# A change to a kernel

A Trainium2 kernel in Tile for eight cores. Each change is traced through the code before it is run; then its result is given, and at the end why.

## The inputs

From the reference program:

~~~python
D_MODEL = 2048
BATCH = 1
SEQ = 256
DEPTH = 1
HEAD_DIM = 128
MIX_WIDTH = D_MODEL
NSA_HEADS = MIX_WIDTH // 2 // HEAD_DIM
NSA_KV_GROUPS = 2
NSA_HPG = NSA_HEADS // NSA_KV_GROUPS
MOBA_HEADS = MIX_WIDTH // 2 // HEAD_DIM
CMP_LEN = 32
CMP_STRIDE = 16
CMP_HIDDEN = HEAD_DIM
SEL_LEN = 64
SEL_TOPK = 16
WINDOW = 512
MOBA_BLOCK = 256
MOBA_TOPK = 3
D_FF = 4 * D_MODEL
ROPE_THETA = 10000.0
EPS = 1e-6
NSA_Q_CHUNK = 64
MOBA_Q_CHUNK = 16
NSA_Q_W = NSA_HEADS * HEAD_DIM
NSA_KV_W = NSA_KV_GROUPS * HEAD_DIM
NSA_GATE_W = 3 * NSA_HEADS
MOBA_W = MOBA_HEADS * HEAD_DIM
IN_WIDTHS = (NSA_Q_W,) + (NSA_KV_W,) * 6 + (NSA_GATE_W, MOBA_W, MOBA_W, MOBA_W)
IN_COLS = sum(IN_WIDTHS)
kernel_name = 'hymba_nsa_moba_sandwich_adaln_block'
_drawn_inputs = setup_float32
def setup_float32(seed: int = 0) -> dict:
    key = jax.random.key(0)
    ks = jax.random.split(key, 18)
    nrm = lambda k, shape, s: jax.random.normal(k, shape, jnp.float32) * s
    L = DEPTH
    return {
        'x': nrm(ks[0], (BATCH, SEQ, D_MODEL), 1.0),
        'c': nrm(ks[1], (BATCH, D_MODEL), 1.0),
        'w_ada': nrm(ks[2], (L, D_MODEL, 6 * D_MODEL), 0.5 * D_MODEL ** -0.5),
        'b_ada': nrm(ks[3], (L, 6 * D_MODEL), 0.01),
        'pre_norm_mix': 1.0 + nrm(ks[4], (L, D_MODEL), 0.05),
        'post_norm_mix': 1.0 + nrm(ks[5], (L, D_MODEL), 0.05),
        'w_in': nrm(ks[6], (L, D_MODEL, IN_COLS), D_MODEL ** -0.5),
        'cmp_k_pos': nrm(ks[7], (L, CMP_LEN, HEAD_DIM), 0.1),
        'cmp_k_w1': nrm(ks[8], (L, CMP_LEN * HEAD_DIM, CMP_HIDDEN), (CMP_LEN * HEAD_DIM) ** -0.5),
        'cmp_k_w2': nrm(ks[9], (L, CMP_HIDDEN, HEAD_DIM), CMP_HIDDEN ** -0.5),
        'cmp_v_pos': nrm(ks[10], (L, CMP_LEN, HEAD_DIM), 0.1),
        'cmp_v_w1': nrm(ks[11], (L, CMP_LEN * HEAD_DIM, CMP_HIDDEN), (CMP_LEN * HEAD_DIM) ** -0.5),
        'cmp_v_w2': nrm(ks[12], (L, CMP_HIDDEN, HEAD_DIM), CMP_HIDDEN ** -0.5),
        'w_o': nrm(ks[13], (L, MIX_WIDTH, D_MODEL), MIX_WIDTH ** -0.5),
        'pre_norm_ffn': 1.0 + nrm(ks[14], (L, D_MODEL), 0.05),
        'post_norm_ffn': 1.0 + nrm(ks[15], (L, D_MODEL), 0.05),
        'w_up': nrm(ks[16], (L, D_MODEL, D_FF), D_MODEL ** -0.5),
        'w_down': nrm(ks[17], (L, D_FF, D_MODEL), D_FF ** -0.5),
    }
def setup_float32(seed=0):
    import zlib
    import numpy as np
    out = dict(_drawn_inputs(seed))
    spreads = {}
    factors = {'b_ada': 3.394,
     'pre_norm_mix': 4.004,
     'post_norm_mix': 3.463,
     'cmp_k_pos': 8.0,
     'cmp_v_pos': 9.184,
     'pre_norm_ffn': 3.57,
     'post_norm_ffn': 3.918}
    for name, (base, spread) in spreads.items():
        noise = np.random.default_rng([zlib.crc32(name.encode()), seed]).standard_normal(out[name].shape)
        drawn = base * np.exp(spread * noise) if base else spread * noise
        out[name] = __import__('jax').numpy.asarray(drawn.astype(out[name].dtype))
    for name, factor in factors.items():
        out[name] = (out[name] * factor).astype(out[name].dtype)
    return out
def setup_inputs():
    return {k: jnp.asarray(v).astype(jnp.bfloat16) for k, v in setup_float32(0).items()}
~~~

## The kernel

This version passes the check below. Parts that the changes do not touch are left out, as marked.

~~~python
import math
import ml_dtypes
import numpy as np
import concourse.bass as bass
from concourse import mybir
from concourse.libnrt import (
    TRN2_NUM_CORES_PER_NODE as NODE,
    PhysicalAddress,
    get_dma_mask_from_physical,
    logical_to_physical_core_id,
)
from concourse.kernels.custom_comms.operand import DstId, remote_transfer
BF = mybir.dt.bfloat16
# ... lines 14 to 18 left out
D = 2048
T = 256
DH = 128
EPS = 1e-6
NEG = -1e30
INV_RT_D = 1.0 / math.sqrt(D)
# ... lines 25 to 28 left out
def _routes(logical, node4, dsts, per):
    src = logical_to_physical_core_id(logical, node4, trn_type="TRN2")
# ... lines 31 to 33 left out
    for d, dst in sorted(cand, key=lambda c: get_dma_mask_from_physical(src, c[1]).bit_count()):
        free = get_dma_mask_from_physical(src, dst) & ~taken
# ... lines 36 to 40 left out
        out.append((d, DstId(rid=pa.rid, pnc=pa.pnc), mask))
    return out
def _tables():
# ... lines 44 to 48 left out
    sc = DH ** -0.5
    rope = np.concatenate([cos, sin], 1).astype(np.float32)
    role = np.zeros((2, 128, 6), np.float32)
    role[0] = [1, 0, sc, 0, 0, 1]
    role[1] = [0, 1, 1, 0, sc, 0]
    p = np.arange(128)
    ident = np.eye(128)
# ... lines 56 to 61 left out
    cb = np.concatenate([ident, mask, cm.reshape(128, 32), tok], 1).astype(ml_dtypes.bfloat16)
    bones = (p[:, None] // 8 == p[None, :] // 8).astype(np.float32)
    return rope, role, cb, bones
def kernel(tc, ins, outs):
# ... lines 66 to 70 left out
    dep = mybir.DependencyInfo(mybir.DependencyClass.Sync, mybir.DependencyReason.DATA)
    chain = []
    window = [3]
    held = []
    def load(dst, src, small=False):
        h = nc.sync.dma_start(out=dst, in_=src)
        if small:
            return h
        if len(chain) >= window[0]:
            tc.add_manual_dep(h.ins, chain[-window[0]].ins.name, dep, reason="load window")
        while held:
            tc.add_manual_dep(h.ins, held.pop().ins.name, dep, reason="an exchange goes first")
        chain.append(h)
        return h
    with (
        tc.sbuf_pool(name="w", bufs=1) as wp,
        tc.sbuf_pool(name="a", bufs=1) as ap,
        tc.sbuf_pool(name="tmp", bufs=2) as tp,
        tc.sbuf_pool(name="w8", bufs=12) as w8,
        tc.psum_pool(name="pm", bufs=3) as pm,
        tc.psum_pool(name="pss", bufs=3) as ps_s,
        tc.psum_pool(name="pst", bufs=2) as ps_t,
    ):
# ... lines 94 to 97 left out
        kvr = ap.tile([128, 6, 272], BF, name="kvr")
        qkr = ap.tile([128, 4, 256], BF, name="qkr")
        call = ap.tile([128, 8, 32], F32, name="call")
        orx = [[ap.tile([128, 1024], BF, name=f"orx{h}{q}") for q in range(2)] for h in range(2)]
        hrx = [ap.tile([128, 8, 16, 16], BF, name=f"hrx{h}") for h in range(2)]
        drx = [[ap.tile([128, n], BF, name=f"drx{h}{q}") for q, n in enumerate(w_)]
               for h, w_ in enumerate([[1024, 1024], [1024, 512, 512]])]
        frx = [ap.tile([128, 8, 256], BF, name=f"frx{h}") for h in range(2)]
        shared = [modall, modall2, modall3, modall4, kvr, qkr, call, *orx[0], *orx[1], *hrx, *drx[0], *drx[1], *frx]
# ... lines 107 to 113 left out
        def vload(dst, n, key):
            nc.sync.dma_start(out=dst[16 * n:16 * n + 16, :], in_=ins[key][0].rearrange("(k f) -> k f", k=16))
        vec1 = wp.tile([32, 128], BF, name="vec1")
        vec2 = wp.tile([48, 128], BF, name="vec2")
        x = w8.tile([128, 2, D], BF, name="w8")
        load(x[:, 0], ins["x"][0, 0:128, :])
# ... lines 120 to 123 left out
        load(x[:, 1], ins["x"][0, 128:256, :])
        ident = cb[:, 0:128]
# ... lines 126 to 132 left out
        nc.sync.dma_start(out=brow[:], in_=ins["b_ada"][0:1, :].rearrange("o (j c) -> o j c", j=6)[:, :, bass.ds(pid * 256, 256)])
        wada = {}
        def load_ada(j):
            wada[j] = w8.tile([128, 16, 256], BF, name="w8")
            v = ins["w_ada"][0, :, bass.ds(pid * 256 + 2048 * j, 256)].rearrange("(k p) c -> p k c", p=128)
            for q in range(2):
# ... lines 139 to 149 stand in the diff
        hT = w8.tile([128, 16, T], BF, name="w8")
        load_in(0, 0)
        wu, wd = [], []
        wuv = ins["w_up"][0].rearrange("(k p) c -> p k c", p=128)
        wdv = ins["w_down"][0].rearrange("(k p) c -> p k c", p=128)
        def load_up(n):
            m, q = divmod(n, 2)
            if q == 0:
                wu.append(w8.tile([128, 16, 256], BF, name="w8"))
            load(wu[m][:, 8 * q:8 * q + 8], wuv[:, 8 * q:8 * q + 8, 256 * m:256 * m + 256])
        def load_down():
            n = len(wd)
            w = w8.tile([128, 8, 512], BF, name="w8")
            wd.append(w)
# ... lines 164 to 168 left out
        ):
# ... lines 170 to 182 left out
            def inv_sqrt(dst, src):
                lg = tp.tile([128, 1], F32, name="lg")
                nc.scalar.activation(lg[:], src, AF.Ln, bias=eps[:])
                nc.scalar.activation(dst, lg[:], AF.Exp, scale=-0.5)
            def gather(dst, src):
                sem = next(sems)
                inc = cc.remote_dma_broadcast_einops(dst, src, remote_sem=sem, repeat="R p f -> S p R f")
                cc.wait_inc(sem, inc, acquire=[dst])
            def alltoall(dst, src):
                sem = next(sems)
                inc = cc.remote_dma_broadcast_einops(dst, src, remote_sem=sem, rearrange="R (S t) f -> S (R t) f",
# ... lines 194 to 199 left out
            for q in range(2):
                sqx = tp.tile([128, D], BF, name="osrc")
                nc.scalar.activation(sqx[:], x[:, q], AF.Square, scale=INV_RT_D, accum_out=ss[:, q:q + 1])
                inv_sqrt(rstd[:, q:q + 1], ss[:, q:q + 1])
                nc.vector.tensor_scalar(diag[:, q], ident, rstd[:, q:q + 1], None, op0=ALU.mult)
            pv = ps_t.tile([128, 32], BF, name="pt")
            nc.tensor.transpose(pv[:], vec1[:], ident[0:32, 0:32])
            px = {}
            for q in range(2):
                for g in range(2):
                    px[q, g] = (ps_s.tile([128, 8, 128], BF, name="sc") if q and g else pm.tile([128, 8, 128], BF, name="mm"))
                    for k in range(8):
                        nc.tensor.transpose(px[q, g][:, k], x[:, q, 1024 * g + 128 * k:1024 * g + 128 * k + 128], ident)
# ... lines 213 to 216 left out
            nc.scalar.activation(ec[:], vt[:, 0:16], AF.Exp, scale=-1.0)
            nc.vector.tensor_scalar(ec[:], ec[:], 1.0, None, op0=ALU.add)
            nc.vector.reciprocal(ec[:], ec[:])
            sil = ap.tile([128, 16], BF, name="sil")
            nc.vector.tensor_mul(sil[:], ec[:], vt[:, 0:16])
            for q in range(2):
                pb_ = ps_t.tile([128, 128], F32, name="pt")
                nc.tensor.matmul(pb_[:], lhsT=ones[:], rhs=diag[:, q], start=True, stop=True)
                nc.scalar.copy(rstdB[:, q], pb_[:])
# ... lines 226 to 231 stand in the diff
                    for i in range(2):
                        c = 2 * n + i
                        nc.tensor.matmul(pa[:, c:c + 1], lhsT=brow[0:1, j, 128 * i:128 * i + 128],
                                         rhs=one[0:1, 0:1], start=True, stop=False)
                        for k in range(16):
                            nc.tensor.matmul(pa[:, c:c + 1], lhsT=wada[j][:, k, 128 * i:128 * i + 128],
                                             rhs=sil[:, k:k + 1], start=False, stop=(k == 15))
                return nc.scalar.copy(ms, pa[:, 0:2 * len(js)])
# ... lines 240 to 245 stand in the diff
            load(rope[:], rope_d[:, :])
            role = wp.tile([128, 6], F32, name="role")
            load(role[:], role_d[bass.ds(par, 1), :, :].rearrange("o p c -> p (o c)"), small=True)
# ... lines 249 to 258 stand in the diff
            for k in range(16):
                a_, b_ = am[:, k // 2, k % 2:k % 2 + 1], modall[:, k // 2, k % 2:k % 2 + 1]
                if k % 3 == 1:
                    nc.scalar.activation(hT[:, k], xsT[k // 8][:, k % 8], AF.Identity, scale=a_, bias=b_)
                else:
                    nc.vector.tensor_scalar(hT[:, k], xsT[k // 8][:, k % 8], a_, b_, op0=ALU.mult, op1=ALU.add)
            rtab = []
            for s in range(3):
                rt = wp.tile([128, 2, 256], F32, name=f"rtab{s}")
                nc.gpsimd.tensor_scalar(rt[:, 0], rope[:, 0:256], role[:, 2 * s:2 * s + 1], role[:, 2 * s + 1:2 * s + 2],
# ... lines 269 to 278 stand in the diff
                        nc.tensor.matmul(pc[:], lhsT=wc[s][:, k, 128 * i:128 * i + 128], rhs=hT[:, k],
                                         start=(k == 0), stop=(k == 15))
                    half = tp.tile([128, 256], F32, name="half")
                    nc.scalar.copy(half[0:64], pc[64:128])
                    nc.scalar.copy(half[64:128], pc[0:64])
                    t1 = tp.tile([128, 256], F32, name="t1")
# ... lines 285 to 290 stand in the diff
                if sent:
                    slot, counts, src = sent[0]
                    if counts[r]:
                        cc.wait_inc(slot, counts[r], acquire_for_writing=[src], block_collective=True)
            def arms():
                for arm in tc.SwitchCoreId([ENG.Pool], n=4 * NODE):
# ... lines 297 to 299 left out
            def send(s):
                y = ys[s]
                sem, mine = next(sems), next(sems)
                for arm, r in arms():
                    if s == 0:
                        if r < 6:
                            cc.remote_dma_fused([
                                remote_transfer(dst_ids=[did], dma_engine_mask=m, remote_sem=sem.sem,
                                                src=y[:, d // 4], dst=kvr[:, r, 0:256])
                                for d, did, m in _routes(arm.logical, arm.node_id_4 & 1, list(range(8)), 2)], local_sem=mine)
                    else:
                        slot = (r & 1) + 2 * (s - 1)
                        cc.remote_dma_fused([
                            remote_transfer(dst_ids=[did], dma_engine_mask=m, remote_sem=sem.sem,
                                            src=y[:, d & 1], dst=qkr[:, slot])
                            for d, did, m in _routes(arm.logical, arm.node_id_4 & 1, [r & 6, r | 1], 8)], local_sem=mine)
                sent[:] = [(mine, [16 if s or r < 6 else 0 for r in range(8)], y[:])]
                cc.wait_inc(sem, 12 if s == 0 else 16, acquire=[kvr[:] if s == 0 else qkr[:, 2 * s - 2:2 * s]],
                            expected_ns=2000)
            held.append(project(0))
            send(0)
            cw1 = wp.tile([128, 2, 8, 128], BF, name="cw1")
            cw2 = wp.tile([128, 2, 128], BF, name="cw2")
# ... lines 323 to 332 stand in the diff
                for q in range(2):
                    nc.tensor.transpose(pvt[:, q], srcv[:, 128 * q:128 * q + 128], ident)
                nc.scalar.copy(V[b][:], pvt[:])
            qn, qm = qkr[:, 3], qkr[:, 0]
            keys = [kvr[:, 2], kvr[:, 4], qkr[:, 1]]
            kc = ap.tile([128, 16], BF, name="kc")
            vc = ap.tile([16, 128], BF, name="vc")
            nm = [ap.tile([128, 4], F32, name=f"nm{h}") for h in range(2)]
            sm = [ap.tile([128, 4], F32, name=f"sm{h}") for h in range(2)]
            nm3 = ap.tile([128, 2], F32, name="nm3")
            sm3 = ap.tile([128, 2], F32, name="sm3")
            place, P, PT = {}, {}, {}
# ... lines 345 to 348 left out
            def score(h, b, where):
                w = 128 * (h + 1)
                qs = slice(128 * h, 128 * h + 128)
                place[h, b] = where
                if b < 3:
                    nc.tensor.matmul(where, lhsT=(qm if b == 2 else qn)[:, qs], rhs=keys[b][:, 0:w], start=True, stop=False)
                    nc.tensor.matmul(where[:, w - 128:w], lhsT=ident, rhs=cmask, start=False, stop=True)
                else:
                    nc.tensor.matmul(where, lhsT=qn[:, qs], rhs=kc[:], start=True, stop=False)
                    nc.tensor.matmul(where, lhsT=ident, rhs=kmask[:, h], start=False, stop=True)
            def lows(dst, src):
                nc.vector.tensor_reduce(dst, src, AX.X, ALU.max, negate=True)
            def power(h, b):
                if b < 3:
                    n_, s_ = nm[h][:, b:b + 1], sm[h][:, b:b + 1]
                else:
                    n_, s_ = nm3[:, h:h + 1], sm3[:, h:h + 1]
                nc.scalar.activation(P[h, b][:], place[h, b], AF.Exp, bias=n_, accum_out=s_)
            def weigh(h, b):
                p_ = P[h, b][:]
                if b == 2:
                    nc.vector.tensor_scalar(p_, p_, sm[h][:, 2:3], None, op0=ALU.mult)
                elif b == 3:
                    nc.vector.tensor_scalar(p_, p_, sm3[:, h:h + 1], gt[:, h, 0:1], op0=ALU.mult, op1=ALU.mult)
                else:
                    nc.vector.tensor_scalar(p_, p_, sm[h][:, b:b + 1], gt[:, h, b + 1:b + 2], op0=ALU.mult, op1=ALU.mult)
            def flip(h, b):
                pT = ps_t.tile([128, h + 1, 128], BF, name="pt")
                if b == 3:
                    nc.tensor.transpose(pT[0:16, 0], P[h, b][:], ident)
                    nc.vector.tensor_copy(PT[h, b][0:16, 0], pT[0:16, 0])
                    return
                for k in range(h + 1):
                    nc.tensor.transpose(pT[:, k], P[h, b][:, 128 * k:128 * k + 128], ident)
                if b == 0:
                    nc.scalar.copy(PT[h, b][:], pT[:])
                else:
                    nc.vector.tensor_copy(PT[h, b][:], pT[:])
            def mix(h):
                pn = ps_t.tile([128, 2, 128], F32, name="pt")
                for k in range(h + 1):
                    nc.tensor.matmul(pn[:, 1], lhsT=V[2][:, k], rhs=PT[h, 2][:, k], start=(k == 0), stop=(k == h))
                for b in range(2):
                    for k in range(h + 1):
                        nc.tensor.matmul(pn[:, 0], lhsT=V[b][:, k], rhs=PT[h, b][:, k], start=(b == 0 and k == 0), stop=False)
                nc.tensor.matmul(pn[:, 0], lhsT=vc[:], rhs=PT[h, 3][0:16, 0], start=False, stop=True)
                oT = ap.tile([128, 2, 128], BF, name=f"oT{h}")
                nc.vector.tensor_copy(oT[:], pn[:])
                return oT
            def out_proj(h, oT, osrc, n):
                pw = pm.tile([128, 512], F32, name="mm")
                for s in range(2):
                    nc.tensor.matmul(pw[:], lhsT=oT[:, s], rhs=wo[:, s, 512 * n:512 * n + 512],
                                     start=(s == 0), stop=(s == 1))
                if n % 2:
                    nc.scalar.copy(osrc[:, 512 * n:512 * n + 512], pw[:])
                    alltoall(orx[h][n // 2][:], osrc[:, 1024 * (n // 2):1024 * (n // 2) + 1024])
                else:
                    nc.vector.tensor_copy(osrc[:, 512 * n:512 * n + 512], pw[:])
            wo = w8.tile([128, 2, D], BF, name="w8")
            def load_wo(s):
                load(wo[:, s], ins["w_o"][0, bass.ds(pid * 128 + 1024 * s, 128), :])
# ... lines 411 to 415 left out
            def rows(vec, name):
                pr_ = ps_t.tile([128, 2, 128], BF, name="pt")
                vb = vec.rearrange("p (c i) -> p i c", i=2)
                wide = ap.tile([128, 2, 16, 8], BF, name=name + "w")
                for i in range(2):
                    nc.vector.tensor_copy(wide[:, i], vb[:, i].unsqueeze(1).broadcast_to([128, 16, 8]))
                    nc.tensor.transpose(pr_[:, i], wide[:, i].rearrange("p t c -> p (t c)"), ident)
# ... lines 423 to 432 stand in the diff
                jk = tp.tile([128, 256], F32, name="jk")
                sq = ap.tile([128, 1], F32, name=name)
                nc.scalar.activation(jk[:], src, AF.Square, scale=INV_RT_D, accum_out=sq[:])
                return sq
            def across(sq, name):
                pq = ps_t.tile([128, 1], F32, name="pt")
                nc.tensor.matmul(pq[:], lhsT=bones[:], rhs=sq[:], start=True, stop=True)
                rs = ap.tile([128, 1], F32, name=name)
                inv_sqrt(rs[:], pq[:])
# ... lines 442 to 466 stand in the diff
                                     af[:].unsqueeze(3).broadcast_to([128, 8, 2, 16]))
                done = nc.vector.tensor_add(hsrc[:], v1[:], modall4[:, :, 0:2].unsqueeze(3).broadcast_to([128, 8, 2, 16]))
# ... lines 469 to 477 stand in the diff
                nc.tensor.transpose(pp[:], cpos[:], ident[0:16, 0:16])
                posT = ap.tile([128, 2, 8], BF, name="posT")
                nc.vector.tensor_copy(posT[:], pp[:].rearrange("p (s l) -> p s l", s=2))
# ... lines 481 to 494 stand in the diff
                bones = wp.tile([128, 128], F32, name="bones")
                load(bones[:], bones_d[:, :], small=True)
                xown = wp.tile([128, 2, 256], BF, name="xown")
# ... lines 498 to 613 stand in the diff
            pus = {}
            def up(h, m):
                if m % 4 == 0:
                    pus[h] = pm.tile([128, 4, 128], F32, name="mm")
                pu = pus[h]
                for k in range(16):
                    nc.tensor.matmul(pu[:, m % 4].rearrange("p (r t) -> p r t", r=8),
                                     lhsT=wu[m // 2][:, k, 128 * (m % 2):128 * (m % 2) + 128], rhs=hrx[h][:, :, k],
                                     start=(k == 0), stop=(k == 15))
                if m % 4 == 3:
# ... lines 624 to 643 stand in the diff
                pd = pm.tile([128, 512], F32, name="mm")
                for m in range(8):
                    nc.tensor.matmul(pd[:], lhsT=fT[h][:, m], rhs=wd[n][:, m], start=(m == 0), stop=(m == 7))
                to = dsrc[h][:, 512 * n:512 * n + 512]
                if n == 3:
                    nc.vector.tensor_copy(to[:, 0:256], pd[:, 0:256])
                    done = nc.scalar.copy(to[:, 256:512], pd[:, 256:512])
                else:
                    done = nc.scalar.copy(to, pd[:]) if n % 2 else nc.vector.tensor_copy(to, pd[:])
                if h == 1 and n >= 2:
                    alltoall(drx[h][n - 1][:], to)
                elif n % 2:
                    alltoall(drx[h][n // 2][:], dsrc[h][:, 512 * n - 512:512 * n + 512])
                return done
# ... lines 658 to 669 stand in the diff
                for arm, r in arms():
                    cc.remote_dma_fused([
                        remote_transfer(dst_ids=[did], dma_engine_mask=m, remote_sem=sem.sem,
                                        src=fsrc[:], dst=frx[h][:, r])
                        for d, did, m in _routes(arm.logical, arm.node_id_4 & 1, [0], 8)], local_sem=mine)
                    if r == 0:
                        cc.wait_inc(sem, 64, acquire=[frx[h][:]], expected_ns=2000)
# ... lines 677 to 686 stand in the diff
                down(0, n)
            ms3 = ap.tile([128, 2], F32, name="ms3")
            ada([5], ms3[:])
            gather(modall3[:], ms3[:])
            gfT = ap.tile([128, 8, 2], F32, name="gfT")
# ... lines 692 to 695 left out
            gpf = rows(gfT[:].rearrange("p r i -> p (r i)"), "gpf")
            next(f0)
            down(1, 2)
            next(f0)
            last.append(down(1, 3))
            next(f0)
            next(f1)
            next(f1)
            next(f1)
~~~

## The check

Each version is built for the chip and then run in the instruction-level simulator with its race detector on. The run must end, and the outputs must be finite and agree with the reference within bounds. A version can fail by a data race, a semaphore race, a deadlock, NaN or inf, wrong values, a read of memory that it has not written, or a refusal by the build. The simulator fills memory that was never written with NaN and refuses most reads of bytes that still belong to an earlier tile. Tile gives a tile its slot at its first write; tiles of one tag take their slots in the order in which the code first writes them, while other ready work may be reordered; a deadlock over slots is found when the kernel is built.

## Change 1, to the kernel above

~~~diff
--- before.py
+++ after.py
@@ -139,11 +139,11 @@
                 load(wada[j][:, 8 * q:8 * q + 8], v[:, 8 * q:8 * q + 8])
         load_ada(0)
         load_ada(1)
-        wc = []
+        wc = {}
         offs = [pid * 256 + KV0, par * 1024 + pair * 256 + QM0, ((pid + 1) & 1) * VM0 + pair * 256]
         def load_in(s, q):
             if q == 0:
-                wc.append(w8.tile([128, 16, 256], BF, name="w8"))
+                wc[s] = w8.tile([128, 16, 256], BF, name="w8")
             v = ins["w_in"][0, :, bass.ds(offs[s], 256)].rearrange("(k p) c -> p k c", p=128)
             load(wc[s][:, 8 * q:8 * q + 8], v[:, 8 * q:8 * q + 8])
         xsT = [w8.tile([128, 8, T], F32, name="w8") for _ in range(2)]
@@ -226,6 +226,11 @@
                 for g in range(2):
                     nc.vector.tensor_mul(xsT[g][:, :, 128 * q:128 * q + 128], px[q, g][:],
                                          rstdB[:, q].unsqueeze(1).broadcast_to([128, 8, 128]))
+            def warm(src, widths):
+                for w_ in widths:
+                    scratch = pm.tile([128, 512], F32, name="mm")
+                    nc.tensor.matmul(scratch[:, 0:w_], lhsT=ident, rhs=src[:].rearrange("p a b -> p (a b)")[:, 0:w_],
+                                     start=True, stop=True)
             def ada(js, ms):
                 pa = ps_t.tile([128, 8], F32, name="pt")
                 for n, j in enumerate(js):
@@ -240,6 +245,7 @@
             ms1 = ap.tile([128, 4], F32, name="ms1")
             got = ada([0, 1], ms1[:])
             gather(modall[:], ms1[:])
+            warm(x, [512] * 4 + [384])
             held.append(got)
             load_in(0, 1)
             rope = wp.tile([128, 512], F32, name="rope")
@@ -249,10 +255,10 @@
             cpos = wp.tile([16, 128], BF, name="cpos")
             for s, n in enumerate("kv"):
                 load(cpos[8 * s:8 * s + 8, :], ins[f"cmp_{n}_pos"][0, bass.ds(quad * 8, 8), :], small=True)
+            load_in(2, 0)
+            load_in(2, 1)
             load_in(1, 0)
             load_in(1, 1)
-            load_in(2, 0)
-            load_in(2, 1)
             am = ap.tile([128, 8, 2], F32, name="am")
             nc.vector.scalar_tensor_tensor(am[:], modall[:, :, 2:4], 1.0, pre_m.rearrange("p (r i) -> p r i", i=2),
                                            op0=ALU.add, op1=ALU.mult)
@@ -269,10 +275,10 @@
                                         op0=ALU.mult, op1=ALU.add)
                 nc.gpsimd.tensor_scalar(rt[:, 1], rope[:, 256:512], role[:, 2 * s:2 * s + 1], None, op0=ALU.mult)
                 rtab.append(rt)
-            ys = []
-            def project(s):
+            ys = {}
+            def project(s, between=None):
                 y = ap.tile([128, 2, 256], BF, name=f"prj{s}")
-                ys.append(y)
+                ys[s] = y
                 for i in range(2):
                     pc = pm.tile([128, 256], F32, name="mm")
                     for k in range(16):
@@ -285,6 +291,8 @@
                     nc.vector.tensor_mul(t1[:], pc[:], rtab[s][:, 0])
                     nc.vector.tensor_mul(half[:], half[:], rtab[s][:, 1])
                     done = nc.vector.tensor_add(y[:, i], t1[:], half[:])
+                    if between and i == 0:
+                        between()
                 return done
             sent = []
             def settle(r):
@@ -323,10 +331,10 @@
             for s, n in enumerate("kv"):
                 load(cw2[:, s], ins[f"cmp_{n}_w2"][0], small=True)
                 load(cw1[:, s], ins[f"cmp_{n}_w1"][0, bass.ds(quad * 1024, 1024), :].rearrange("(l p) c -> p l c", p=128))
+            held.append(project(2))
+            send(2)
             wg = wp.tile([128, 16, 3], BF, name="wg")
             load(wg[:], ins["w_in"][0, :, bass.ds(pid * 3 + GATE0, 3)].rearrange("(k p) c -> p k c", p=128))
-            project(1)
-            send(1)
             V = [ap.tile([128, 2, 128], BF, name=f"V{b}") for b in range(3)]
             def values(b, srcv):
                 pvt = ps_t.tile([128, 2, 128], BF, name="pt")
@@ -423,10 +431,11 @@
                 r_ = ap.tile([128, 256], F32, name=name)
                 nc.scalar.copy(r_[:], pr_[:].rearrange("p i f -> p (i f)"))
                 return r_
-            def fold(parts):
-                pf = ps_s.tile([128, 256], F32, name="sc")
+            def fold(parts, pf=None, only=None):
+                if pf is None:
+                    pf = ps_s.tile([128, 256], F32, name="sc")
                 cols = [p_[:, 256 * c:256 * c + 256] for p_ in parts for c in range(p_.shape[1] // 256)]
-                for c in range(8):
+                for c in only or range(8):
                     nc.tensor.matmul(pf[:], lhsT=sel[:, c], rhs=cols[c], start=(c == 0), stop=(c == 7))
                 return pf
             def sumsq(src, name):
@@ -442,25 +451,44 @@
                 return rs
             gpT = ap.tile([128, 8, 2], F32, name="gpT")
             af = ap.tile([128, 8, 2], F32, name="af")
-            gpm = None
             x2 = [ap.tile([128, 256], F32, name=f"x2{h}") for h in range(2)]
+            st = [ap.tile([128, 4], F32, name=f"st{h}") for h in range(2)]
+            pfs = {}
+            def own_square(h):
+                jk = tp.tile([128, 256], F32, name="jk")
+                nc.scalar.activation(jk[:], xown[:, h], AF.Square, scale=INV_RT_D, accum_out=st[h][:, 3:4])
             def post(h):
-                pf = fold(orx[h])
-                sq = sumsq(pf[:], f"sa{h}")
+                fold(orx[h], pfs[h], range(4, 8))
                 yield
-                r1 = across(sq, f"r1{h}")
-                t_ = tp.tile([128, 256], F32, name="pn")
-                nc.vector.scalar_tensor_tensor(t_[:], pf[:], r1[:], gpm[:], op0=ALU.mult, op1=ALU.mult)
-                nc.vector.tensor_add(x2[h][:], t_[:], xown[:, h])
-                sq = sumsq(x2[h][:], f"sb{h}")
+                pf = pfs[h]
+                u = tp.tile([128, 256], F32, name="pn")
+                jk = tp.tile([128, 256], F32, name="jk")
+                nc.vector.tensor_mul(u[:], pf[:], gpm[:])
+                nc.scalar.activation(jk[:], pf[:], AF.Square, scale=INV_RT_D, accum_out=st[h][:, 0:1])
+                jk2 = tp.tile([128, 256], F32, name="jk2")
+                nc.vector.tensor_tensor_reduce(jk2[:], u[:], xown[:, h], 2.0 / D, 0.0, ALU.mult, ALU.add, st[h][:, 1:2])
+                jk = tp.tile([128, 256], F32, name="jk")
+                nc.scalar.activation(jk[:], u[:], AF.Square, scale=INV_RT_D, accum_out=st[h][:, 2:3])
+                pq = ps_t.tile([128, 4], F32, name="pt")
+                nc.tensor.matmul(pq[:], lhsT=bones[:], rhs=st[h][:], start=True, stop=True)
                 yield
-                r2 = across(sq, f"r2{h}")
-                u = tp.tile([128, 256], BF, name="u")
-                nc.vector.tensor_scalar(u[:], x2[h][:], r2[:], None, op0=ALU.mult)
+                r1 = ap.tile([128, 1], F32, name=f"r1{h}")
+                inv_sqrt(r1[:], pq[:, 0:1])
+                q4 = ap.tile([128, 4], F32, name=f"q4{h}")
+                nc.vector.tensor_copy(q4[:], pq[:])
+                m = ap.tile([128, 1], F32, name=f"m{h}")
+                nc.vector.tensor_scalar(m[:], q4[:, 2:3], r1[:], q4[:, 1:2], op0=ALU.mult, op1=ALU.add)
+                nc.vector.tensor_scalar(m[:], m[:], r1[:], q4[:, 3:4], op0=ALU.mult, op1=ALU.add)
+                nc.vector.tensor_scalar(m[:], m[:], 0.0, None, op0=ALU.max)
+                r2 = ap.tile([128, 1], F32, name=f"r2{h}")
+                inv_sqrt(r2[:], m[:])
+                nc.vector.scalar_tensor_tensor(x2[h][:], u[:], r1[:], xown[:, h], op0=ALU.mult, op1=ALU.add)
+                ub = tp.tile([128, 256], BF, name="u")
+                nc.vector.tensor_scalar(ub[:], x2[h][:], r2[:], None, op0=ALU.mult)
                 yield
                 pu = ps_t.tile([128, 2, 16, 8], BF, name="pt")
                 for i in range(2):
-                    nc.tensor.transpose(pu[:, i].rearrange("p t c -> p (t c)"), u[:, 128 * i:128 * i + 128], ident)
+                    nc.tensor.transpose(pu[:, i].rearrange("p t c -> p (t c)"), ub[:, 128 * i:128 * i + 128], ident)
                 v1 = tp.tile([128, 8, 2, 16], F32, name="v1")
                 hsrc = ap.tile([128, 8, 2, 16], BF, name=f"hsrc{h}")
                 nc.vector.tensor_mul(v1[:], pu[:].rearrange("p i t c -> p c i t"),
@@ -469,9 +497,7 @@
                 gather(hrx[h][:].rearrange("p r k t -> p r (k t)"), hsrc[:].rearrange("p c i t -> p (c i t)"))
                 yield done
             def busy(n):
-                for _ in range(n):
-                    scratch = pm.tile([128, 512], F32, name="mm")
-                    nc.tensor.matmul(scratch[:], lhsT=ident, rhs=hT[:, 0:2].rearrange("p k t -> p (k t)"), start=True, stop=True)
+                warm(hT, [512] * n)
             hands = tc.manual_schedule(engines={ENG.DVE, ENG.Activation})
             with hands:
                 pp = pm.tile([128, 16], BF, name="mm")
@@ -481,14 +507,14 @@
                 blk = ap.tile([128, 2, 8, 15], BF, name="blk")
                 win = kvr[:, 0:2, bass.ds(vq * 8, 240)].rearrange("p s (i l) -> p s l i", l=16)[:, :, 0:8, :]
                 nc.vector.tensor_add(blk[:], win, posT[:].unsqueeze(3).broadcast_to([128, 2, 8, 15]))
-                held.append(project(2))
+                held.append(project(1))
                 pk = pm.tile([128, 2, 16], F32, name="mm")
                 for s in range(2):
                     for l in range(8):
                         nc.tensor.matmul(pk[:, s, 0:15], lhsT=cw1[:, s, l], rhs=blk[:, s, l], start=(l == 0), stop=(l == 7))
                 held.append(nc.scalar.copy(csrc[:, :, 0:15], pk[:, :, 0:15]))
                 gather(call[:], csrc[:].rearrange("p s i -> p (s i)"))
-                send(2)
+                send(1)
                 load_wo(1)
                 for n, key in enumerate(["post_norm_mix", "pre_norm_ffn", "post_norm_ffn"]):
                     vload(vec2, n, key)
@@ -498,116 +524,123 @@
                 for h in range(2):
                     load(xown[:, h], ins["x"][0, bass.ds(pid * 16 + 128 * h, 16), :].rearrange("t (c f) -> (t c) f", c=8),
                          small=True)
+                window[0] = 2
                 load_ada(2)
                 load_ada(3)
                 load_ada(4)
-                load_up(0)
-                s0 = ps_s.tile([128, 3, 128], F32, name="sc")
+                s0 = ps_s.tile([128, 288], F32, name="sc")
                 s1 = ps_s.tile([128, 2, 256], F32, name="sc")
-                s2 = ps_s.tile([128, 288], F32, name="sc")
-                score(0, 2, s0[:, 2])
-                score(1, 2, s2[:, 0:256])
+                s2 = ps_s.tile([128, 384], F32, name="sc")
+                values(0, kvr[:, 3])
+                values(1, kvr[:, 5])
+                values(2, qkr[:, 2])
+                for b in range(2):
+                    score(0, b, s0[:, 128 * b:128 * b + 128])
+                for b in range(2):
+                    score(1, b, s1[:, b])
                 pg = pm.tile([128, 2, 4], F32, name="mm")
                 for q in range(2):
                     for k in range(16):
                         nc.tensor.matmul(pg[:, q, 0:3], lhsT=hT[:, k, 128 * q:128 * q + 128], rhs=wg[:, k],
                                          start=(k == 0), stop=(k == 15))
-                lows(nm[0][:, 2:3], place[0, 2])
-                power(0, 2)
-                lows(nm[1][:, 2:3], place[1, 2])
-                power(1, 2)
+                gt = ap.tile([128, 2, 4], F32, name="gt")
                 hid = ap.tile([128, 32], F32, name="hid")
+                eh = ap.tile([128, 32], F32, name="eh")
+                hb = ap.tile([128, 2, 16], BF, name="hb")
+                lows(nm[0][:, 0:2], s0[:, 0:256].rearrange("p (b k) -> p b k", b=2))
+                power(0, 0)
+                nc.scalar.activation(gt[:, :, 0:3], pg[:, :, 0:3], AF.Exp, scale=-1.0)
+                power(0, 1)
                 nc.vector.tensor_reduce(hid[:], call[:, bass.ds(vg, 4), :].rearrange("p r f -> p f r"), AX.X, ALU.add)
-                eh = ap.tile([128, 32], F32, name="eh")
                 nc.scalar.activation(eh[:], hid[:], AF.Exp, scale=-1.0)
-                gt = ap.tile([128, 2, 4], F32, name="gt")
-                nc.scalar.activation(gt[:, :, 0:3], pg[:, :, 0:3], AF.Exp, scale=-1.0)
-                values(0, kvr[:, 3])
-                values(1, kvr[:, 5])
-                nc.vector.reciprocal(sm[0][:, 2:3], sm[0][:, 2:3])
-                weigh(0, 2)
-                hb = ap.tile([128, 2, 16], BF, name="hb")
+                nc.vector.tensor_scalar(gt[:, :, 0:3], gt[:, :, 0:3], 1.0, None, op0=ALU.add)
+                nc.vector.reciprocal(gt[:, :, 0:3], gt[:, :, 0:3])
+                lows(nm[1][:, 0:2], s1[:])
+                power(1, 0)
+                power(1, 1)
                 nc.vector.tensor_scalar(eh[:], eh[:], 1.0, None, op0=ALU.add)
                 nc.vector.reciprocal(eh[:], eh[:])
                 nc.vector.tensor_mul(hb[:].rearrange("p s i -> p (s i)"), eh[:], hid[:])
-                nc.vector.reciprocal(sm[1][:, 2:3], sm[1][:, 2:3])
-                weigh(1, 2)
-                nc.vector.tensor_scalar(gt[:, :, 0:3], gt[:, :, 0:3], 1.0, None, op0=ALU.add)
-                nc.vector.reciprocal(gt[:, :, 0:3], gt[:, :, 0:3])
-                busy(4)
-                for b in range(2):
-                    score(0, b, s0[:, b])
-                for b in range(2):
-                    score(1, b, s1[:, b])
                 pcv = pm.tile([128, 256], F32, name="mm")
                 nc.tensor.matmul(pcv[:, 0:16], lhsT=cw2[:, 0], rhs=hb[:, 0], start=True, stop=True)
                 nc.tensor.matmul(pcv[0:16, 128:256], lhsT=hb[:, 1], rhs=cw2[:, 1], start=True, stop=True)
-                lows(nm[0][:, 0:2], s0[:, 0:2])
-                power(0, 0)
-                power(0, 1)
+                nc.vector.reciprocal(sm[0][:, 0:2], sm[0][:, 0:2])
+                weigh(0, 0)
                 nc.vector.tensor_copy(kc[:], pcv[:, 0:16])
+                nc.scalar.copy(vc[:], pcv[0:16, 128:256])
+                weigh(0, 1)
+                score(0, 2, s2[:, 0:128])
+                score(1, 2, s2[:, 128:384])
                 for h in range(2):
-                    score(h, 3, s2[:, 256 + 16 * h:272 + 16 * h])
-                flip(0, 2)
-                values(2, qkr[:, 2])
-                lows(nm3[:], s2[:, 256:288].rearrange("p (h i) -> p h i", h=2))
+                    score(h, 3, s0[:, 256 + 16 * h:272 + 16 * h])
+                flip(0, 0)
+                flip(0, 1)
+                lows(nm[0][:, 2:3], place[0, 2])
+                power(0, 2)
+                lows(nm3[:], s0[:, 256:288].rearrange("p (h i) -> p h i", h=2))
                 nc.vector.tensor_scalar(nm3[:], nm3[:], 1e20, None, op0=ALU.min)
                 power(0, 3)
                 power(1, 3)
-                busy(4)
-                nc.vector.reciprocal(sm[0][:, 0:2], sm[0][:, 0:2])
-                weigh(0, 0)
-                weigh(0, 1)
-                nc.vector.tensor_copy(vc[:], pcv[0:16, 128:256])
-                flip(0, 0)
-                flip(0, 1)
+                lows(nm[1][:, 2:3], place[1, 2])
+                power(1, 2)
+                nc.vector.reciprocal(sm[0][:, 2:3], sm[0][:, 2:3])
+                weigh(0, 2)
+                flip(0, 2)
                 nc.vector.tensor_scalar(sm3[:], sm3[:], 1e-30, None, op0=ALU.max)
                 nc.vector.reciprocal(sm3[:], sm3[:])
                 weigh(0, 3)
                 flip(0, 3)
-                lows(nm[1][:, 0:2], s1[:])
-                power(1, 0)
-                power(1, 1)
-                busy(2)
-                oT0 = mix(0)
-                osrc = [tp.tile([128, D], BF, name="osrc") for _ in range(2)]
-                flip(1, 2)
-                out_proj(0, oT0, osrc[0], 0)
-                nc.vector.reciprocal(sm[1][:, 0:2], sm[1][:, 0:2])
+                nc.vector.reciprocal(sm[1][:, 0:3], sm[1][:, 0:3])
                 weigh(1, 0)
                 weigh(1, 1)
-                weigh(1, 3)
-                out_proj(0, oT0, osrc[0], 1)
+                oT0 = mix(0)
                 flip(1, 0)
                 flip(1, 1)
+                osrc = [tp.tile([128, D], BF, name="osrc") for _ in range(2)]
+                out_proj(0, oT0, osrc[0], 0)
+                weigh(1, 3)
+                weigh(1, 2)
+                out_proj(0, oT0, osrc[0], 1)
                 flip(1, 3)
+                flip(1, 2)
                 out_proj(0, oT0, osrc[0], 2)
                 oT1 = mix(1)
                 out_proj(0, oT0, osrc[0], 3)
                 ada([2], ms2[:])
                 gather(modall2[:], ms2[:])
-                for n in range(4):
-                    out_proj(1, oT1, osrc[1], n)
                 pv2 = ps_t.tile([128, 48], BF, name="pt")
                 nc.tensor.transpose(pv2[:], vec2[:], ident[0:48, 0:48])
                 nc.vector.tensor_copy(vt2[:], pv2[:])
+                own_square(0)
+                own_square(1)
+                for n in range(4):
+                    out_proj(1, oT1, osrc[1], n)
                 nc.vector.tensor_mul(gpT[:], modall2[:], post_m)
+                gpm = rows(gpT[:].rearrange("p r i -> p (r i)"), "gpm")
                 p0, p1 = post(0), post(1)
+                for h in range(2):
+                    pfs[h] = ps_s.tile([128, 256], F32, name="sc")
+                fold(orx[0], pfs[0], range(4))
                 next(p0)
-                gpm = rows(gpT[:].rearrange("p r i -> p (r i)"), "gpm")
                 ada([3], ms4[:, 0:2])
+                next(p0)
+                fold(orx[1], pfs[1], range(4))
+                next(p1)
                 held.append(ada([4], ms4[:, 2:4]))
                 gather(modall4[:], ms4[:])
+                window[0] = 3
+                load_up(0)
                 load_up(1)
                 next(p0)
-                busy(4)
-                next(p0)
-                busy(4)
+                next(p1)
                 nc.vector.scalar_tensor_tensor(af[:], modall4[:, :, 2:4], 1.0, pre_f, op0=ALU.add, op1=ALU.mult)
                 held.append(next(p0))
                 next(p1)
+                busy(4)
+                held.append(next(p1))
                 for n in range(2, 8):
                     load_up(n)
+                busy(3)
             for _ in range(4):
                 load_down()
             fT = [ap.tile([128, 8, 128], BF, name=f"fT{h}") for h in range(2)]
@@ -624,20 +657,9 @@
                     rl = tp.tile([128, 4, 128], F32, name="rl")
                     nc.scalar.activation(rl[:], pu[:], AF.Relu)
                     nc.vector.tensor_mul(fT[h][:, m - 3:m + 1], rl[:], rl[:])
-            up(0, 0)
-            next(p1)
-            up(0, 1)
-            next(p1)
-            up(0, 2)
-            next(p1)
-            for m in range(3, 6):
-                up(0, m)
-            for m in range(4):
-                up(1, m)
-            for m in range(6, 8):
-                up(0, m)
-            for m in range(4, 8):
-                up(1, m)
+            for h, m in [(0, 0), (0, 1), (0, 2), (0, 3), (1, 0), (1, 1), (1, 2), (1, 3),
+                         (0, 4), (0, 5), (0, 6), (0, 7), (1, 4), (1, 5), (1, 6), (1, 7)]:
+                up(h, m)
             load_ada(5)
             dsrc = [tp.tile([128, D], BF, name="osrc") for h in range(2)]
             def down(h, n):
@@ -658,12 +680,12 @@
             def final(h):
                 pf = fold(drx[h])
                 sq = sumsq(pf[:], f"sd{h}")
+                t_ = tp.tile([128, 256], F32, name="pn")
+                nc.vector.tensor_mul(t_[:], pf[:], gpf[:])
                 yield
                 r3 = across(sq, f"r3{h}")
-                t_ = tp.tile([128, 256], F32, name="pn")
-                nc.vector.scalar_tensor_tensor(t_[:], pf[:], r3[:], gpf[:], op0=ALU.mult, op1=ALU.mult)
                 fsrc = ap.tile([128, 256], BF, name=f"fsrc{h}")
-                nc.vector.tensor_add(fsrc[:], t_[:], x2[h][:])
+                nc.vector.scalar_tensor_tensor(fsrc[:], t_[:], r3[:], x2[h][:], op0=ALU.mult, op1=ALU.add)
                 yield
                 sem = next(sems)
                 mine = next(sems)
@@ -677,10 +699,10 @@
                     if h == 1:
                         cc.wait_inc(mine, 8, acquire_for_writing=[fsrc[:]], block_collective=True)
                 sent[:] = [(mine, [8] * 8, fsrc[:])]
-                st = nc.sync.dma_start(
+                put = nc.sync.dma_start(
                     out=out[0, 128 * h:128 * h + 128, :].rearrange("(r t) (c f) -> (t c) r f", r=8, c=8),
                     in_=frx[h][:])
-                tc.add_manual_dep(st.ins, last[0].ins.name, dep, reason="the last exchange goes first")
+                tc.add_manual_dep(put.ins, last[0].ins.name, dep, reason="the last exchange goes first")
                 yield
             last = []
             for n in range(4):
~~~

### Trace

1. The diff, in order:
   - `wc` becomes a dict.
   - `warm` is added (tag `mm`) and called on `x`.
   - `load_in(2,*)` moves ahead of `load_in(1,*)`; `ys` becomes a dict; `project` gains an unused `between`.
   - `project(2)`/`send(2)` swap places with `project(1)`/`send(1)`.
   - `fold` can run in halves into a given bank.
   - `post` is rewritten around `st`, `pq` [128,4], `q4`, `m`, tags `jk2`, `pn`, `u`.
   - `busy` calls `warm`.
   - The attention schedule inside `hands` is reordered, with `s0` [128,288], `s1` [128,2,256], `s2` [128,384].
   - `window[0]` becomes 2, then 3; `load_up(0)` moves.
   - The `up` order changes; `final` multiplies by `gpf` early; `st` is renamed `put`.

2. Keys. `wc[s]` is set at q=0 before either half loads. `project(2)` reads `wc[2]`, `rtab[2]` and writes `ys[2]`; `send(2)` reads `ys[2]`. A list would have put s=2 at index 1, and the dicts remove that. Sound.

3. Do the receive slots follow the swap? `slot = (r & 1) + 2 * (s - 1)` gives 2,3 for s=2 and 0,1 for s=1, and the acquire is `qkr[:, 2 * s - 2:2 * s]`, the same pairs. `values(2, qkr[:, 2])` and `qn = qkr[:, 3]` depend on `send(2)`; `qm` and `keys[2]` depend on `send(1)`. Each wait is 16 with its own `next(sems)`, taken in the same order on every core. `sent` after either send holds 16 for all r, so the settle count is unchanged. The body of `arms` is partly left out, but its inputs keep their form.

4. `warm(x, [512] * 4 + [384])`: `x` is [128,2,2048] bf16, viewed as 4096 columns, so 0:512 is inside row 0, loaded long before. Each scratch is one 2 KiB bank, written by a start=True matmul and never read, so its release needs only that matmul. Does the longer life of `x` jam `w8`? First writes run `x`, `wada0`, `wada1`, `wc0`, two `xsT`, `wc2`, `wc1`, `hT`, `wo`, `wada2`, `wada3`: 12. `wada4` is the thirteenth and can take a slot freed by `x`, `wada0` or `wada1`, all done without any later load. `wu0..3` are 14 to 17, `wd` 18 to 21, `wada5` 22. The first eight tiles cover up to the twentieth; the twenty-first can take `wo`, `wada2` or `hT`. `busy(3)` reads `hT` but depends on no `wd` load. No cycle.

5. Can `held` tie a load to something that needs a later load? `project(2)` is popped by the `wg` load; it needs `wc2`, `rope`, `role`, `hT`, all earlier. `project(1)` and the `csrc` copy are popped by `load_wo(1)`; they need `wc1`, `cw1`, `cpos`, earlier. `ada([4])` is popped by `load_up(0)` and needs `wada4`, earlier. The two `hsrc` adds are popped by `load_up(2)`; they need `wo` and `wada` tiles already loaded. With window 2, `chain[-2]` is an earlier load; back at 3 likewise. This closes.

6. Score banks. s0: columns 0:128 and 128:256 hold b=0,1; later 256:272 and 272:288 hold b=3. Does the start=True of `score(h,3)` spoil the earlier scores? The Trainium skill's PSUM page says `first_mm` clears bits over the bank and not data; the earlier groups were finished, so their values stay. The PE write against the DVE and ACT reads of that bank is ordered by bank-level dependencies. s2 holds 0:128 and 128:384 in sequence; s1 two 256-column groups exactly filling a bank.

7. Softmax operands, h=0 first: `lows(nm[0][:, 0:2])` precedes `power(0,0)` and `power(0,1)`; the reciprocal of `sm[0][:, 0:2]` follows both; `gt` is finished before `weigh(0,0)`. `nm[0][:, 2:3]` precedes `power(0,2)`. `sm3` is clamped and inverted after both b=3 powers and before `weigh(0,3)` and `weigh(1,3)`. The reciprocal `sm[1][:, 0:3]` follows `power(1,0)`, `(1,1)` and `(1,2)`. `mix(0)` follows four h=0 flips; `mix(1)` follows four h=1 flips. `vc` is now copied by ScalarE from PSUM, a legal read.

8. Half folds. `range(4)` is truthy, so `only or range(8)` picks it; c=0 starts, c=1..3 accumulate from `orx[h][0]`; `range(4, 8)` adds columns from `orx[h][1]`, c=7 stopping. Between the halves another start=True must not land in the same bank: `pfs[0]` and `pfs[1]` are separate `sc` tiles and `sc` has three slots. All three score tiles are out of use by then. The group survives.

9. `post`, trip by trip. #1 of p0 folds; `ada([3])`; #2 computes `u`, squares and `pq`; #1 of p1; `ada([4])`; #3 of p0; #2 of p1; #4 of p0 (hsrc); #3 of p1; #4 of p1. The fourth yield is `done`, so both `held` appends get an instruction. `gpm` is assigned before the first `next`. `st` column 3 is written by `own_square`, 0 and 2 by ScalarE, 1 by VectorE: all four before the matmul with `bones`. No NaN column.

10. `pt` has two slots: order `pr_`, pa3, pq0, pa4, pq1, pu0, pu1. pq1 needs pq0 or pa4 gone; pq0 ends at `tensor_copy(q4)`, in p0 #3, ahead of p1 #2 on VectorE; pa4 ends at a ScalarE copy ahead of p0 #3. In the fixed DVE and ACT orders no reader waits behind its own successor. `pn`, `u` and `jk2` each have two tiles for two h; `jk` needs only rotation on ScalarE.

11. Algebra: x2 = r1·u + xown, so mean square = r1²·mean(u²) + r1·(2/D)Σu·x + mean(x²). The code's `m` is (q2·r1 + q1)·r1 + q3, with 2.0/D in q1 and INV_RT_D inside the squares. Equal; fp32 and clamped at 0. `tensor_tensor_reduce` takes two SBUF inputs starting at one partition, with an fp32 output; its argument order is not stated, but scale, initial value, two ops and accumulator fit the positions given.

12. `up` keeps m runs 0..3 and 4..7 per h unbroken, so each `pus[h]` is filled before its Relu. `final`: `t_ = pf*gpf` then `t_*r3 + x2`, the same product regrouped; `gpf` exists before the first `next(f0)`; two `pn` slots serve f0 and f1. Growth is about 2 KiB for `jk2`, with `sa`/`sb` tiles gone.

13. Weighing: no fault survives. The riskiest new access is the `pq` matmul over `st`, closed by `own_square` and the three statistics ahead of it; the remaining doubt is the one new instruction's call form. The forecast is a pass.

Verdict before the run: it passes the check (chance of passing: 80 in 100).

### Result

The version passed the check.

## Why change 1 passed

A near version read memory that it had not written, or went out of bounds:

~~~text
concourse.bass_interp.WorkerFailure: Worker process crashed during simulation: 1 (exit code 1), 6 (exit code 1), 8 (exit code 1)
Worker 1 raised RuntimeError: Attempt to read data for sbuf tensor sm1_1784 (id: 84) accessed memory that's partially uninitialized
(The other workers' errors are in this exception's `raised`, and on stderr.)
~~~

From that version to this one:

~~~diff
--- before.py
+++ after.py
@@ -591,5 +591,5 @@
                 weigh(0, 3)
                 flip(0, 3)
-                nc.vector.reciprocal(sm[1][:], sm[1][:])
+                nc.vector.reciprocal(sm[1][:, 0:3], sm[1][:, 0:3])
                 weigh(1, 0)
                 weigh(1, 1)
~~~

The easiest place to break was the merge of row half 1's denominators. `sm[h]` is `ap.tile([128, 4], F32, ...)`, but `power(h, b)` writes `sm[h][:, b:b + 1]` just for b = 0, 1, 2. For b = 3 it writes `sm3[:, h:h + 1]`. So column 3 of `sm[1]` gets no write.

The kernel before the change took two narrow reciprocals, `sm[1][:, 2:3]` and `sm[1][:, 0:2]`. The change merges them into `nc.vector.reciprocal(sm[1][:, 0:3], sm[1][:, 0:3])`. It follows `power(1, 0)`, `power(1, 1)` and `power(1, 2)`, so all three columns it reads are written.

The near version differs in that line alone: `sm[1][:]` read four columns. Its message names `sm1_1784` as "partially uninitialized", which fits three of four columns written. No other printed line uses column 3 of `sm[1]`, yet the read itself is refused. The deciding rule, from the check's description, is that a read of memory the version has not written fails. Column coverage comes from the code.

The other new reads close too. Columns 0 to 3 of `st[h]` all have writers before the `pq` matmul, and the half folds keep separate banks in `pfs[0]` and `pfs[1]`.

On a chip. No chip run of this version is shown, and a pass in the simulator leaves that open.

The trace in hindsight. Step 7 decided it: "The reciprocal `sm[1][:, 0:3]` follows `power(1,0)`, `(1,1)` and `(1,2)`". It checked the order, and named `sm3` for b = 3, but did not record that `sm[1]` has a fourth column that nothing writes, which is what the near version trips on.

One step is incomplete in detail. Step 10 says "pq0 ends at `tensor_copy(q4)`"; `inv_sqrt(r1[:], pq[:, 0:1])` also reads it on ScalarE, so the slot is free after both reads, both issued in p0 #3. The conclusion holds.

The pass settles, for the build and simulator, the doubt on the argument form of `tensor_tensor_reduce`, and the slot order of `w8` and `pt`. Steps 3 and 4 rested partly on left-out lines (`arms`, `load_down`).

To carry over. When narrow operations on slices of a tile are merged into one, count which columns the writers fill and compare that with the merged slice, since a tile may be declared wider than what is written.
